# A change to a kernel

A Trainium2 kernel in raw Bass. Each change is traced through the code before it is run; then its result is given, and at the end why.

## The inputs

From the reference program:

~~~python
D_MODEL = 2048
BATCH = 1
SEQ = 256
DEPTH = 1
DEC_BATCH = 8
DEC_SEQ = 1
PAST_LEN = 2048
PAGE_SIZE = 128
HEAD_DIM = 128
N_HEADS = D_MODEL // HEAD_DIM
N_HEADS_SB = N_HEADS // 4
N_HEADS_MEM = 4
N_HEADS_DIL = N_HEADS - N_HEADS_SB - N_HEADS_MEM
W_DIL = N_HEADS_DIL * HEAD_DIM
W_SB = N_HEADS_SB * HEAD_DIM
W_MEM = N_HEADS_MEM * HEAD_DIM
PROJ_W = 3 * W_DIL + 3 * W_SB + W_MEM
DIL_PATTERNS = ((128, 1), (512, 4), (2048, 16))
WIN_MAX = max(w for w, _ in DIL_PATTERNS)
N_MEM = 256
D_FF = ((8 * D_MODEL // 3 + 255) // 256) * 256
ROPE_THETA = 10000.0
RMS_EPS = 1e-6
HALF_STEP = 0.5
Q_BLOCK = 128
ATTN_SCALE = HEAD_DIM ** -0.5
SB_BIAS_INIT = -6.0
POOL_NUM, POOL_DEN = 5, 4
kernel_name = 'hymba_dilated_stickbreak_memory_decoder_step'
~~~

The reference program's inputs, by name, type and shape:

~~~text
x_prompt: float32 [1, 256, 2048]
x_sample: float32 [8, 1, 2048]
mem_prompt: float32 [1, 256, 2048]
cache_win_k: float32 [1, 8, 2048, 8, 128]
cache_win_v: float32 [1, 8, 2048, 8, 128]
cache_sb_k: float32 [1, 160, 128, 4, 128]
cache_sb_v: float32 [1, 160, 128, 4, 128]
cache_mem_k: float32 [1, 8, 256, 4, 128]
cache_mem_v: float32 [1, 8, 256, 4, 128]
page_table: int32 [8, 16]
g_ffn1_pre: float32 [1, 2048]
w_ffn1_gu: float32 [1, 2048, 11264]
w_ffn1_down: float32 [1, 5632, 2048]
g_ffn1_post: float32 [1, 2048]
g_mix_pre: float32 [1, 2048]
w_in: float32 [1, 2048, 5120]
sb_bias: float32 [1, 4]
g_mem: float32 [1, 2048]
w_mem_kv: float32 [1, 2048, 1024]
g_out_a: float32 [1, 1024]
g_out_b: float32 [1, 512]
g_out_m: float32 [1, 512]
w_out: float32 [1, 2048, 2048]
g_mix_post: float32 [1, 2048]
g_ffn2_pre: float32 [1, 2048]
w_ffn2_gu: float32 [1, 2048, 11264]
w_ffn2_down: float32 [1, 5632, 2048]
g_ffn2_post: float32 [1, 2048]
~~~

## The kernel

This version passes the check below. Parts that the changes do not touch are left out, as marked.

~~~python
from contextlib import ExitStack
import numpy as np
import concourse.bass as bass
from concourse import mybir
F32 = mybir.dt.float32
F32R = mybir.dt.float32r
I32 = mybir.dt.int32
ACT = mybir.ActivationFunctionType
ALU = mybir.AluOpType
AX = mybir.AxisListType
P = 128
D_MODEL = 2048
SEQ = 256
DEC = 8
TOK = SEQ + DEC
# ... lines 16 to 18 left out
PAST = 2048
PAGE = 128
PAGES = PAST // PAGE
HD = 128
H_WIN, H_SB, H_MEM = 8, 4, 4
HEADS = H_WIN + H_SB + H_MEM
W_WIN, W_SB, W_MEM = H_WIN * HD, H_SB * HD, H_MEM * HD
N_MEM = 256
# ... lines 27 to 31 left out
AHEAD = 3
# ... lines 33 to 36 left out
CH_FFN2 = CH_OUT + 16
CH_END = CH_FFN2 + 12 * FF_STEPS
G_MEM, G_PRE1, G_POST1, G_PREM, G_OUT, G_POSTM, G_PRE2, G_POST2 = range(0, 128, 16)
IN_GROUPS = [0, 1, 6, 9, 2, 3, 7, 4, 5, 8]
KB, VA, VB = 8, 12, 20
WIN_PARTS = [(1920, 1, 128), (0, 16, 96), (1536, 4, 96)]
# ... lines 43 to 48 stand in the diff
    with ExitStack() as ctx:
        def sb(name, shape, dt=F32, where=ctx):
# ... lines 51 to 61 stand in the diff
        G = sb("G", [P, P])
        ident = sb("ident", [P, P])
        ones = sb("ones", [P, P])
        tri = sb("tri", [P, P])
        cosT = sb("cosT", [P, TOK])
        sinT = sb("sinT", [P, TOK])
        win_count = sb("win_count", [P, 2, SEQ])
        sb_mask = sb("sb_mask", [P, 2, SEQ])
# ... lines 70 to 72 left out
        bias = sb("bias", [P, H_SB])
        pages = sb("pages", [1, DEC * PAGES], I32)
        root = sb("root", [P, TOK])
        r_pre = sb("r_pre", [P, TOK])
        r_post = sb("r_post", [P, TOK])
        sq = sb("sq", [P, 2, TOK])
        acc = sb("acc", [P, 3, TOK])
        with ExitStack() as part:
            xh = sb("xh", [P, KT, TOK], F32R, part)
            xl = sb("xl", [P, KT, TOK], F32R, part)
# ... lines 83 to 89 stand in the diff
        xh_space = sb("xh_space", [P, 2 * KT * TOK])
        with ExitStack() as part:
            x_rows = sb("x_rows", [P, 2, D_MODEL], F32, part)
        with ExitStack() as part:
            qT = sb("qT", [P, HEADS, TOK], F32, part)
        y = sb("y", [P, KT, TOK])
        with ExitStack() as part:
# ... lines 97 to 100 left out
        with ExitStack() as part:
            mem_rows = sb("mem_rows", [P, 2, D_MODEL], F32, part)
            memvT = sb("memvT", [P, H_MEM, N_MEM], F32, part)
            mem_out = sb("mem_out", [P, 2, W_MEM], F32, part)
        with ExitStack() as part:
            sb("keys_half", [P, VA * TOK], F32, part)
            zt = sb("zt", [P, 512], F32, part)
# ... lines 108 to 113 stand in the diff
            gain_rows = sb("gain_rows", [P, P], F32, part)
        with ExitStack() as part:
            swap = sb("swap", [P, 8, TOK], F32, part)
        v_rows = sb("v_rows", [P, 2, 12 * HD])
        with ExitStack() as part:
            q_s = sb("q_s", [DEC, D_MODEL], F32, part)
        with ExitStack() as part:
            q_rows = sb("q_rows", [P, D_MODEL], F32, part)
        with ExitStack() as part:
            sm = sb("sm", [P, 2, 2, SEQ], F32, part)
            pT = sb("pT", [P, 2, 2, SEQ], F32, part)
        head_space = sb("head_space", [P, D_MODEL])
        zsb = sb("zsb", [P, PAGES, DEC, H_SB])
        zw = sb("zw", [P, DEC, 3, H_WIN])
        zm = sb("zm", [P, DEC, 2, H_MEM])
        zb = sb("zb", [P, 96])
        small = sb("small", [P, 6, 96])
# ... lines 131 to 136 stand in the diff
        first_loaded, const_loaded, rows_loaded, mem_loaded = sem("first_loaded"), sem("const_loaded"), sem("rows_loaded"), sem("mem_loaded")
        eps_ready = sem("eps_ready")
        gains_turned, gains_ready = sem("gains_turned"), sem("gains_ready")
        turned, turn_read = sem("turned"), sem("turn_read")
        NORMS = ["mem", "ffn1", "post1", "mix", "out_a", "out_b", "out_m", "postm", "ffn2", "post2"]
        PREPS = ["mem", "ffn1", "mix", "out", "ffn2"]
        squared = {s: sem(f"squared_{s}") for s in NORMS}
        summed = sem("summed")
        rooted = sem("rooted")
        r_ready = sem("r_ready")
        x_ready = {s: sem(f"x_ready_{s}") for s in ("mix", "out", "ffn2", "end")}
        xh_ready = {s: sem(f"xh_ready_{s}") for s in PREPS}
        xl_ready = {s: sem(f"xl_ready_{s}") for s in PREPS}
        g_done, u_done, d_done = ([sem(f"{n}_done{l}") for l in range(2)] for n in "gud")
        g_read, silu_done, gate_ready, u_read, hh_made, hl_made, y_added = (
            [sem(f"{n}{l}") for l in range(2)]
            for n in ("g_read", "silu_done", "gate_ready", "u_read", "hh_made", "hl_made", "y_added"))
        memp_done, memp_read = sem("memp_done"), sem("memp_read")
        mem_turned, mem_rows_made = sem("mem_turned"), sem("mem_rows_made")
        in_done, in_read = sem("in_done"), sem("in_read")
        out_done, out_read = sem("out_done"), sem("out_read")
        roped, dve_step, act_step, pool_step = sem("roped"), sem("dve_step"), sem("act_step"), sem("pool_step")
        q_turned, q_s_made, q_stored = sem("q_turned"), sem("q_s_made"), sem("q_stored")
        kv_turned, kv_rows_made, stored = sem("kv_turned"), sem("kv_rows_made"), sem("stored")
        q_loaded = [sem(f"q_loaded{i}") for i in range(2)]
        k_loaded = [sem(f"k_loaded{i}") for i in range(K_SLOTS)]
        v_loaded = [sem(f"v_loaded{i}") for i in range(V_SLOTS)]
        x_parked, x_back, kv_scaled, sample_sq = (sem(n) for n in ("x_parked", "x_back", "kv_scaled", "sample_sq"))
# ... lines 165 to 171 stand in the diff
        s_soft, s_spent, s_rem, s_arg, s_weight = (
            sem(n) for n in ("s_soft", "s_spent", "s_rem", "s_arg", "s_weight"))
        banks_open = sem("banks_open")
        mem_stored, y_stored = sem("mem_stored"), sem("y_stored")
        rows_stored = [sem(f"rows_stored{i}") for i in range(2)]
        sample_out = sem("sample_out")
        scored, s_free, a_made, e_made, p_made, b_done, c_made, pt_made, o_done, o_read = (
            sem(n) for n in ("scored", "s_free", "a_made", "e_made", "p_made", "b_done", "c_made", "pt_made",
                             "o_done", "o_read"))
        y_turned, y_rows_made = sem("y_turned"), [sem(f"y_rows_made{i}") for i in range(2)]
        def nth(name):
            return NORMS.index(name) + 1
# ... lines 184 to 187 left out
        def per_head(ap, n):
            return ap.rearrange("p (b h) -> p b h", h=n)
        def heads_first(ap):
            return ap.rearrange("p h b -> p b h")
        def over_heads(t, n):
            return t[:].rearrange("p (a t) -> p a t", a=1).to_broadcast([P, n, TOK])
        def take_rows(eng, r):
# ... lines 195 to 198 left out
            if r % 2 == 0:
                eng.activation(dst, src, ACT.Copy).then_inc(y_rows_made[0], 1)
# ... lines 201 to 204 left out
        def _(sp):
            def load_const(tile, src):
                sp.dma_start(tile, src).then_inc(const_loaded, 16)
# ... lines 208 to 211 left out
            for tile, src in ((gain_rows, gains), (ident, consts["ident"]), (ones, consts["ones"])):
# ... lines 213 to 252 left out
            def load_in(n):
                g, c = divmod(n, 4)
                if n < 40:
                    src, col = win_, IN_GROUPS[g]
                else:
                    src, col = wout, g - 10
                load_chunk(CH_IN + n, c, src[:, 4 * c:4 * c + 4, 512 * col:512 * col + 512])
            def load_tile(b, k, dst, done, pool, window, memory):
# ... lines 261 to 267 left out
                elif k < TILES_B - 1:
                    at, step, n = WIN_PARTS[k - PAGES // 2]
                    src = window[0][bass.ds(b, 1)][:, at:at + step * (n - 1) + 1:step]
                    sp.dma_start(dst[0:n], src.rearrange("a p h d -> p (a h d)")).then_inc(done, 32)
                else:
                    src = memory[0][bass.ds(b, 1)].rearrange("a (t p) h d -> p (a t) (h d)", p=P)
                    sp.dma_start(dst.rearrange("p (t n) -> p t n", t=2), src).then_inc(done, 32)
# ... lines 275 to 280 left out
            sp.wait_ge(squared["mix"], KT)
            sp.wait_ge(xl_ready["mix"], KT)
            sp.dma_start(x_park, xT[:].rearrange("p k t -> p (k t)")).then_inc(x_parked, 16)
            sp.wait_ge(const_loaded, 16 * 8)
            sp.wait_ge(q_stored, 16)
            sp.wait_ge(x_parked, 16)
            n = 16 + 6
            for b in range(DEC):
                for k in range(TILES_B):
                    if k == 0:
                        sp.wait_ge(k_used, b * TILES_B + PAGES // 2)
                        load_queries(b, H_WIN, H_SB, q_loaded[0])
                    if k == PAGES // 2:
                        sp.wait_ge(k_used, b * TILES_B + TILES_B)
                        load_queries(b, H_WIN + H_SB, H_MEM, q_loaded[1])
# ... lines 296 to 315 stand in the diff
            ffn(1, CH_FFN2)
            for r in range(12):
                t, q = r % 3, r // 3
                sp.wait_ge(y_rows_made[r % 2], r // 2 + 1)
                if t < 2:
                    dst, src = y_prompt[0, P * t:P * t + P, 512 * q:512 * q + 512], out_rows[:, t]
                else:
                    dst, src = y_sample[:, 0, 512 * q:512 * q + 512], out_rows_s
                sp.dma_start(dst, src[:, 512 * q:512 * q + 512]).then_inc(y_stored, 16)
            sp.wait_ge(y_stored, 16 * 12)
        @block.tensor
        def _(pe):
            def unit(v, slot, rh, rl, k0, bank, width, first, last, done=None, guard=None):
                pe.wait_ge(lo_made, v + 1)
                for j in range(4):
# ... lines 331 to 333 left out
                    for kk in range(2):
# ... lines 335 to 338 left out
                        mm = pe.matmul(out, w_lo, rh(k0 + kk), start=False, stop=last and kk == 1)
                    if last and j < 3:
                        mm.then_inc(done, 1)
                mm.then_inc(unit_used, 1)
            def group(v, width, bank, done, guard, ready=None):
# ... lines 344 to 348 left out
            def sum_partitions(name, bank, a=0, width=TOK):
                pe.wait_ge(squared[name], {"out_a": H_WIN, "out_b": H_SB, "out_m": H_MEM}.get(name, KT))
                pe.matmul(ps[bank][:, 0:width], ones[:], acc[:, a, 0:width], start=True, stop=True
                          ).then_inc(summed, 1)
# ... lines 353 to 355 left out
            for k in range(KT):
                if k >= 4:
                    pe.wait_ge(turn_read, k - 3)
                for t in range(2):
                    mm = pe.transpose(ps[k % 4][:, P * t:P * t + P], mem_rows[:, t, P * k:P * k + P], ident[:])
# ... lines 361 to 378 left out
            for i, src in enumerate((memkT, memvT)):
                for t in range(2):
                    for h in range(H_MEM):
                        mm = pe.transpose(ps[2 * i + t][:, P * h:P * h + P], src[:, h, P * t:P * t + P], ident[:])
# ... lines 383 to 441 left out
            for b in range(4):
                for h in range(4):
                    mm = pe.transpose(ps[4 + b][0:DEC, HD * h:HD * h + HD], qT[:, 4 * b + h, SEQ:TOK], ident[:])
# ... lines 445 to 452 left out
            for r in range(18):
# ... lines 454 to 456 left out
                for h in range(4):
                    src = kv[:, 4 * grp + h]
                    if t < 2:
                        mm = pe.transpose(out[:, HD * h:HD * h + HD], src[:, P * t:P * t + P], ident[:])
                    else:
                        mm = pe.transpose(out[0:DEC, HD * h:HD * h + HD], src[:, SEQ:TOK], ident[:])
# ... lines 463 to 467 left out
            for d in range(1, PAGES):
                w = (PAGES - d) * 32
                mm = pe.matmul(ps[5][:, 0:w], ones[:], spent[:, 512 - w:512], start=False, stop=d == PAGES - 1,
                               skip_group_check=True)
            mm.then_inc(s_rem, 1)
            pe.wait_ge(p_ready, 3)
            for c in range(3):
                pe.matmul(ps[4][:, 0:64], ones[:], zw[:, :, c, :], start=c == 0, stop=c == 2)
            for c in range(2):
                mm = pe.matmul(ps[4][:, 64:96], ones[:], zm[:, :, c, :], start=c == 0, stop=c == 1)
            mm.then_inc(den_done, 1)
            ORDER = list(range(HEADS))
            def score(i):
                h, bank = ORDER[i], i % 2
                if i >= 2:
                    pe.wait_ge(s_free if i - 2 < H_WIN + H_SB else e_made, i - 1)
                if H_WIN <= h < H_WIN + H_SB:
                    for t in range(2):
                        mm = pe.matmul(ps[bank][:, SEQ * t:SEQ * t + SEQ],
                                       kv[:, KB + h - H_WIN, P * t:P * t + P], qT[:, h, 0:SEQ],
                                       start=True, stop=True)
                else:
                    keys = kv[:, h, 0:SEQ] if h < H_WIN else memkT[:, h - H_WIN - H_SB]
                    for t in range(2):
                        mm = pe.matmul(ps[bank][:, SEQ * t:SEQ * t + SEQ], qT[:, h, P * t:P * t + P], keys,
                                       start=True, stop=True)
                mm.then_inc(scored, 1)
            def turn(i):
                h, bank = ORDER[i], 2 + i % 2
# ... lines 497 to 499 left out
                if H_WIN <= h < H_WIN + H_SB:
                    out = ps[bank]
                    pe.matmul(out[:, 0:SEQ], tri[:], spent[:, 0:SEQ], start=True, stop=False)
                    pe.matmul(out[:, 0:SEQ], ones[:], spent[:, SEQ:512], start=False, stop=True)
                    mm = pe.matmul(out[:, SEQ:512], tri[:], spent[:, SEQ:512], start=True, stop=True)
                else:
                    for kt in range(2):
                        for qt in range(2):
                            mm = pe.transpose(ps[bank][:, SEQ * kt + P * qt:SEQ * kt + P * qt + P],
# ... lines 509 to 517 stand in the diff
                        val = v_rows[:, kt, HD * h:HD * h + HD]
# ... lines 519 to 556 stand in the diff
            u_out = unit_of(CH_OUT)
            for g in range(4):
                def guard(j):
                    if g == 0:
                        pe.wait_ge(o_read, HEADS)
                    elif g == 1:
                        wait_one(j, rooted, nth("out_m"))
                    else:
                        pe.wait_ge(out_read, 4 * (g - 2) + j + 1)
                group(u_out + 8 * g, TOK, 4 * ((g + 1) % 2), out_done, guard, xl_ready["out"] if g == 0 else None)
            pe.wait_ge(out_read, 16)
            sum_partitions("postm", 0)
            ffn(1, CH_FFN2, "ffn2", lambda j: wait_one(j, rooted, nth("postm")), lambda j: None, lambda: None)
            pe.wait_ge(rooted, nth("post2"))
            for r in range(12):
# ... lines 572 to 576 left out
                for k in range(4):
                    src = xT[:, 4 * q + k]
                    if t < 2:
                        mm = pe.transpose(ps[r % 8][:, P * k:P * k + P], src[:, P * t:P * t + P], ident[:])
                    else:
                        mm = pe.transpose(ps[r % 8][0:DEC, P * k:P * k + P], src[:, SEQ:TOK], ident[:])
                mm.then_inc(y_turned, 1)
        @block.scalar
        def _(act):
# ... lines 586 to 597 left out
            def upper(name, k, ready, n, gain):
                act.wait_ge(ready, n)
                src = qT if name == "out" else xT
                width = N_MEM if name == "mem" else TOK
# ... lines 602 to 632 left out
            def ffn(l, base, name, ready, ready_n, gain, before):
# ... lines 634 to 654 left out
                with act.Fori(0, (FF_STEPS - 1) // 2) as pair:
                    i = pair * 2 + 1
                    for a in range(2):
                        at = u0 - 8 + 24 * a + AHEAD
# ... lines 659 to 713 left out
            for r in range(18):
                grp, t = r // 3, r % 3
                act.wait_ge(kv_turned, r + 1)
                if grp < 3 or t == 2:
                    slot = used % 2
# ... lines 719 to 774 left out
            def turned_weights(i):
                par = i % 2
                if is_sb(i):
# ... lines 778 to 780 left out
                    act.activation(pT[:, par].rearrange("p t q -> p (t q)"), low[:], ACT.Exp
                                   ).then_inc(s_weight, 1)
                    return
                act.wait_ge(c_made, i + 1)
                if i >= 2:
                    act.wait_ge(o_done, i - 1)
                act.activation(pT[:, par].rearrange("p t q -> p (t q)"), ps[2 + par][:], ACT.Copy
# ... lines 788 to 794 stand in the diff
                    exps(i + 1)
                turned_weights(i)
                if i + 1 < HEADS and is_sb(i + 1):
# ... lines 798 to 803 stand in the diff
            u_out = unit_of(CH_OUT)
            for slot in range(2):
                act.wait_ge(rows_stored[slot], 16 * 6)
            for c in range(8):
                for k in (2 * c, 2 * c + 1):
                    upper("out", k, x_ready["out"], k + 1, None)
# ... lines 810 to 822 left out
        def _(dve):
            steps = 0
            def step(ins):
                nonlocal steps
                ins.then_inc(dve_step, 1)
                steps += 1
            def settle():
                dve.wait_ge(dve_step, steps)
            def split(c, i=0, per=24):
# ... lines 832 to 837 left out
                dve.tensor_tensor(wl[:, c % UNIT_SLOTS], raw[:, (c // 2) % RAW_SLOTS, part],
                                  wh[:, c % UNIT_SLOTS].bitcast(F32), ALU.subtract).then_inc(lo_made, 1)
            def lower(name, k, gain):
                dve.wait_ge(xh_ready[name], k + 1)
                src = qT if name == "out" else xT
                width = N_MEM if name == "mem" else TOK
# ... lines 844 to 895 left out
            def ffn(l, base, name, gain, post_gain, then, bring_in=None):
# ... lines 897 to 937 left out
                with dve.Fori(0, (FF_STEPS - 1) // 2) as pair:
                    i = pair * 2 + 1
                    for a in range(2):
                        at = u0 - 8 + 24 * a
# ... lines 942 to 996 left out
            def sequence(b):
                dve.wait_ge(q_loaded[0], b * 16 + 16)
                for k in range(TILES_B):
                    slot = k % K_SLOTS
                    if k == PAGES // 2:
                        dve.wait_ge(q_loaded[1], b * 32 + 32)
                    dve.wait_ge(k_loaded[slot], b * (32 * TILES_B // K_SLOTS) + 32 * (k // K_SLOTS + 1))
                    def dot(n, at, q_head, col):
                        keys = k_cache[0:n, slot, at:at + HD]
                        return dve.tensor_tensor_reduce(keys, keys, q_rows[0:n, HD * q_head:HD * q_head + HD],
                                                        1.0, 0.0, ALU.mult, ALU.add, zb[0:n, col:col + 1])
                    if k < PAGES // 2:
                        for j in range(2):
                            for h in range(H_SB):
                                ins = dot(P, 512 * j + HD * h, H_WIN + h, 4 * (2 * k + j) + h)
                    elif k < TILES_B - 1:
                        part = k - PAGES // 2
                        for h in range(H_WIN):
                            ins = dot(WIN_PARTS[part][2], HD * h, h, 64 + 8 * part + h)
                    else:
                        for t in range(2):
                            for h in range(H_MEM):
                                ins = dot(P, 512 * t + HD * h, H_WIN + H_SB + h, 88 + 4 * t + h)
                    ins.then_inc(k_used, 1)
                dve.wait_ge(k_used, b * TILES_B + 2 * TILES_B)
                dve.tensor_copy(zsb[:, :, bass.ds(b, 1), :], zb[:, 0:64].rearrange(
                    "p (g b h) -> p g b h", g=PAGES, b=1)).then_inc(z_kept, 1)
                dve.tensor_copy(zw[:, bass.ds(b, 1)].rearrange("p b c h -> p (b c h)"), zb[:, 64:88]
                                ).then_inc(z_kept, 1)
                dve.tensor_copy(zm[:, bass.ds(b, 1)].rearrange("p b c h -> p (b c h)"), zb[:, 88:96]
                                ).then_inc(z_kept, 1)
                dve.wait_ge(z_kept, b * 3 + 3)
# ... lines 1029 to 1038 left out
            dve.tensor_tensor(per_head(small[:, 0, 0:64], H_WIN), heads_first(qT[:, 0:H_WIN, SEQ:TOK]),
                              heads_first(kv[:, 0:H_WIN, SEQ:TOK]), ALU.mult).then_inc(new_prod, 1)
# ... lines 1041 to 1054 left out
            for c in range(3):
                dve.tensor_tensor(zw[:, :, c, :], zw[:, :, c, :], top_w, ALU.subtract).then_inc(p_arg, 1)
            for c in range(2):
                dve.tensor_tensor(zm[:, :, c, :], zm[:, :, c, :], top_m, ALU.subtract).then_inc(p_arg, 1)
# ... lines 1059 to 1061 left out
            for c in range(3):
                dve.tensor_scalar(zw[:, :, c, :], zw[:, :, c, :], part_count[:, c:c + 1], None, ALU.mult
                                  ).then_inc(p_ready, 1)
            dve.wait_ge(s_rem, 1)
            dve.tensor_tensor(low[:], low[:], ps[5][:], ALU.subtract).then_inc(s_arg, 1)
            dve.wait_ge(den_done, 1)
            step(dve.scalar_tensor_tensor(out=small[:, 4, 0:64], in0=small[:, 3, 0:64], scalar=3.0,
                                          in1=ps[4][:, 0:64], op0=ALU.mult, op1=ALU.add))
            step(dve.tensor_copy(small[:, 4, 64:96], ps[4][:, 64:96]))
            step(dve.scalar_tensor_tensor(out=small[:, 5, 0:64], in0=small[:, 3, 0:64], scalar=3.0,
                                          in1=small[:, 5, 0:64], op0=ALU.mult, op1=ALU.mult))
            settle()
            step(dve.reciprocal(small[:, 4], small[:, 4]))
            dve.wait_ge(unit_used, unit_of(CH_IN + 40))
# ... lines 1076 to 1081 stand in the diff
                par = i % 2
                if is_sb(i):
                    dve.wait_ge(e_made, i + 1)
                    step(dve.scalar_tensor_tensor(out=spent[:], in0=zt[:], scalar=0.0, in1=soft[:], op0=ALU.max,
                                                  op1=ALU.add))
                    step(dve.scalar_tensor_tensor(out=low[:], in0=zt[:], scalar=0.0, in1=soft[:], op0=ALU.min,
                                                  op1=ALU.subtract))
                    settle()
                    dve.tensor_tensor(spent[:], spent[:], sb_mask[:].rearrange("p t s -> p (t s)"), ALU.mult
# ... lines 1091 to 1108 left out
                dve.tensor_scalar(mx[:, par, 2:4], mx[:, par, 0:2], -SCALE, None, ALU.mult).then_inc(a_made, 1)
            def second_pass(i):
                par = i % 2
                if is_sb(i):
                    dve.wait_ge(c_made, i + 1)
                    dve.tensor_tensor(low[:], low[:], ps[2 + par][:], ALU.subtract).then_inc(s_arg, 1)
                    dve.wait_ge(s_weight, 2 + i - H_WIN)
# ... lines 1116 to 1120 left out
                if i < H_WIN:
                    for t in range(2):
                        step(dve.tensor_tensor_reduce(sm[:, par, t], sm[:, par, t], win_count[:, t], 1.0, 0.0,
                                                      ALU.mult, ALU.add, mx[:, par, 4 + t:5 + t]))
                    settle()
                step(dve.reciprocal(mx[:, par, 4:6], mx[:, par, 4:6]))
                settle()
                for t in range(2):
                    ins = dve.tensor_scalar(sm[:, par, t], sm[:, par, t], mx[:, par, 4 + t:5 + t], None, ALU.mult)
                ins.then_inc(b_done, 1)
            first_pass(0)
            for i in range(HEADS):
                if i + 1 < HEADS and not is_sb(i + 1):
                    first_pass(i + 1)
# ... lines 1135 to 1148 stand in the diff
                                   qT[:, :, SEQ:TOK], qT[:, :, SEQ:TOK], ALU.mult))
            settle()
            for a, (h, n) in enumerate(((0, H_WIN), (H_WIN, H_SB), (H_WIN + H_SB, H_MEM))):
                dve.tensor_reduce(acc[:, a, SEQ:TOK], zt[:, DEC * h:DEC * (h + n)].rearrange(
                    "p (h b) -> p b h", b=DEC), AX.X, ALU.add).then_inc(sample_sq, 1)
            r_heads = (r_pre, r_post, r_out)
            for name, r in zip(("out_a", "out_b", "out_m"), r_heads):
                invert(name, r)
            dve.wait_ge(r_ready, nth("out_a"))
            dve.wait_ge(r_ready, nth("out_b"))
            dve.wait_ge(r_ready, nth("out_m"))
            dve.wait_ge(sample_out, 3)
            dve.wait_ge(o_read, HEADS)
            def normed(c):
                if c < 8:
                    for h in (2 * c, 2 * c + 1):
                        r = r_heads[0 if h < H_WIN else 1 if h < H_WIN + H_SB else 2]
                        dve.scalar_tensor_tensor(out=qT[:, h], in0=qT[:, h],
                                                 scalar=G[:, G_OUT + h:G_OUT + h + 1], in1=r[:],
                                                 op0=ALU.mult, op1=ALU.mult).then_inc(x_ready["out"], 1)
# ... lines 1169 to 1191 left out
        def _(pool):
            steps = 0
            def settled(ins):
                nonlocal steps
                ins.then_inc(pool_step, 1)
                steps += 1
                pool.wait_ge(pool_step, steps)
            def squares(name, src, tiles, ready, a=0, width=TOK, before=None):
                if before is not None:
                    pool.wait_ge(summed, nth(before))
                for n, k in enumerate(tiles):
                    ready(k)
                    x = src[:, k, 0:width]
                    if n == 0:
                        pool.tensor_tensor(acc[:, a, 0:width], x, x, ALU.mult).then_inc(squared[name], 1)
                        continue
                    settled(pool.tensor_tensor(sq[:, k % 2, 0:width], x, x, ALU.mult))
                    pool.wait_ge(squared[name], n)
                    pool.tensor_tensor(acc[:, a, 0:width], acc[:, a, 0:width], sq[:, k % 2, 0:width], ALU.add
                                       ).then_inc(squared[name], 1)
                pool.wait_ge(squared[name], len(tiles))
            def add_square(name, k, before):
                if k == 0:
                    pool.wait_ge(summed, nth(before))
                pool.wait_ge(sq_made[name], k + 1)
                if k == 0:
                    pool.tensor_copy(acc[:, 0], sq[:, 0]).then_inc(squared[name], 1)
                else:
                    pool.wait_ge(squared[name], k)
                    pool.tensor_tensor(acc[:, 0], acc[:, 0], sq[:, k % 2], ALU.add).then_inc(squared[name], 1)
            def update(name, before=None):
                for k in range(KT):
                    pool.wait_ge(y_scaled[name], k + 1)
                    pool.tensor_tensor(xT[:, k], xT[:, k], y[:, k], ALU.add).then_inc(x_ready[name], 1)
                    if before is not None and k >= 1:
                        add_square(name, k - 1, before)
                if before is not None:
# ... lines 1229 to 1234 stand in the diff
            pool.memset(y[:], 0.0).then_inc(y_added[0], 16)
            squares("ffn1", xT, tiles, lambda k: pool.wait_ge(turn_read, KT + k + 1), before="mem")
            pool.wait_ge(mem_rows_made, 4)
            for t in range(2):
                store(nmk_p[0, 0, P * t:P * t + P].rearrange("s h d -> s (h d)"), mem_out[:, t], mem_stored)
                store(nmv_p[0, 0, P * t:P * t + P].rearrange("s h d -> s (h d)"), memv[:, t], mem_stored)
            def ffn(l):
                with pool.Fori(0, FF_STEPS) as s:
                    for j in range(4):
                        pool.wait_ge(silu_done[l], s * 4 + (j + 1))
                        pool.tensor_tensor(gate[:, j], gate[:, j], r_pre[:], ALU.mult).then_inc(gate_ready[l], 1)
# ... lines 1246 to 1251 left out
            def split(c, i=0):
                pool.wait_ge(hi_made, i * 16 + (c + 1))
                part = slice(2 * (c % 2), 2 * (c % 2) + 2)
                pool.tensor_tensor(wl[:, c % UNIT_SLOTS], raw[:, (c // 2) % RAW_SLOTS, part],
                                   wh[:, c % UNIT_SLOTS].bitcast(F32), ALU.subtract).then_inc(lo_made, 1)
            def scale_kv(g, block):
                for j in range(4):
                    pool.wait_ge(in_read, g * 4 + (j + 1))
                    x = kv[:, bass.ds(block + j, 1)].rearrange("p a t -> p (a t)")
                    pool.tensor_tensor(x, x, r_pre[:], ALU.mult).then_inc(kv_scaled, 1)
# ... lines 1262 to 1278 left out
            for r in range(18):
                grp, t = r // 3, r % 3
                dst_p, dst_s, col = ((nwk_p, nwk_s, 0), (nwk_p, nwk_s, 4), (nsk_p, nsk_s, 0),
                                     (nwv_p, nwv_s, 0), (nwv_p, nwv_s, 4), (nsv_p, nsv_s, 0))[grp]
                if t < 2:
                    dst = dst_p[0, 0, P * t:P * t + P, col:col + 4].rearrange("s h d -> s (h d)")
                else:
                    dst = dst_s[0, :, 0, col:col + 4].rearrange("s h d -> s (h d)")
                pool.wait_ge(kv_rows_made, r + 1)
                if grp < 3 or t == 2:
                    store(dst, rows[0:(P if t < 2 else DEC), used % 2], rows_stored[used % 2])
                    used += 1
                else:
# ... lines 1292 to 1301 stand in the diff
            update("ffn2", "postm")
            pool.memset(y[:], 0.0).then_inc(y_added[1], 16)
            ffn(1)
            for k in range(KT):
                add_square("post2", k, "ffn2")
            update("end")
# ... lines 1308 to 1310 left out
def shape_constants():
    f = np.float32
    p = np.arange(P)
    inv_freq = np.power(f(10000.0), -np.arange(HD // 2, dtype=f) / f(HD // 2))
    pos = np.concatenate([np.arange(SEQ), np.full(DEC, PAST)]).astype(f)
# ... lines 1316 to 1321 left out
    before = (s.T < q.T).astype(f)
    parts = np.zeros((P, 3), f)
    for c, (at, step, n) in enumerate(WIN_PARTS):
# ... lines 1325 to 1336 left out
def kernel(x_prompt, x_sample, mem_prompt, cache_win_k, cache_win_v, cache_sb_k, cache_sb_v,
# ... lines 1338 to 1346 left out
    def given(name, a):
        a = _np.ascontiguousarray(a)
        arrays[name] = a
        return nc.dram_tensor(name, a.shape, _mybir.dt.from_np(a.dtype), kind="ExternalInput").ap()
# ... lines 1351 to 1370 left out
~~~

## The check

Each version is built for the chip and then run in the instruction-level simulator with its race detector on. The run must end, and the outputs must be finite and agree with the reference within bounds. A version can fail by a data race, a semaphore race, a deadlock, NaN or inf, wrong values, a read of memory that it has not written, or a refusal by the build. The simulator fills memory that was never written with NaN and refuses most reads of bytes that still belong to an earlier tile.

## Change 1, to the kernel above

~~~diff
--- before.py
+++ after.py
@@ -43,6 +43,23 @@
 TILES_B = PAGES // 2 + 3 + 1
 K_SLOTS = 4
 V_SLOTS = 6
+SPLIT_SLOTS = 3
+V_TILES = DEC * TILES_B
+SHARE = 7
+def sum_of(tile, j):
+    b, k = divmod(tile, TILES_B)
+    if k < PAGES // 2:
+        return 4 * b, k == 0 and j == 0, k == PAGES // 2 - 1 and j == 1
+    if k < TILES_B - 1:
+        return 4 * b + 1 + j, k == PAGES // 2, k == TILES_B - 2
+    return 4 * b + 3, j == 0, j == 1
+def tile_rows(tile):
+    k = tile % TILES_B
+    return WIN_PARTS[k - PAGES // 2][2] if PAGES // 2 <= k < TILES_B - 1 else P
+def sums_ended(tile):
+    return [sum_of(tile, j)[0] for j in range(2) if tile >= 0 and sum_of(tile, j)[2]]
+def share(i):
+    return range(min(SHARE * i, V_TILES), min(SHARE * (i + 1), V_TILES))
 def decoder_step(nc, x_prompt, x_sample, mem_prompt, win_k, win_v, sb_k, sb_v, mem_k, mem_v, page_table,
                  gains, w_gu, w_down, w_in, sb_bias, w_mem_kv, w_out, consts, outs):
     (y_prompt, y_sample, nwk_p, nwv_p, nsk_p, nsv_p, nmk_p, nmv_p, nwk_s, nwv_s, nsk_s, nsv_s) = outs
@@ -51,11 +68,19 @@
             return where.enter_context(nc.sbuf_tensor(name, shape, dt))
         def sem(name):
             return ctx.enter_context(nc.semaphore(name))
+        with ExitStack() as part:
+            sb("first_chunks", [P, 2, 4, 512], F32, part)
+            vh = [sb(f"vh{i}", [P, 1024], F32R, part) for i in range(2)]
+            vl = [sb(f"vl{i}", [P, 1024], F32R, part) for i in range(2)]
         raw = sb("raw", [P, RAW_SLOTS, 4, 512])
         wh = sb("wh", [P, UNIT_SLOTS, 2, 512], F32R)
         wl = sb("wl", [P, UNIT_SLOTS, 2, 512], F32R)
         with ExitStack() as part:
             k_cache = sb("k_cache", [P, K_SLOTS, 1024], F32, part)
+        with ExitStack() as part:
+            weights = sb("weights", [P, 2 * TILES_B, DEC, 8], F32R, part)
+            sums = sb("sums", [8, 3, 512], F32, part)
+            vl.append(sb("vl2", [P, 1024], F32R, part))
         xT = sb("xT", [P, KT, TOK])
         memkT = sb("memkT", [P, H_MEM, N_MEM])
         memv = sb("memv", [P, 2, W_MEM])
@@ -83,7 +108,9 @@
         with ExitStack() as part:
             v_cache = sb("v_cache", [P, V_SLOTS, 1024], F32, part)
             rows = sb("rows", [P, 2, 512], F32, part)
-            mask_far = sb("mask_far", [P, 2, SEQ], F32, part)
+            vh.append(sb("vh2", [P, 1024], F32R, part))
+        with ExitStack() as part:
+            o_rows = sb("o_rows", [DEC, 2, D_MODEL], F32, part)
         with ExitStack() as part:
             out_rows = sb("out_rows", [P, 2, D_MODEL], F32, part)
             out_rows_s = sb("out_rows_s", [DEC, D_MODEL], F32, part)
@@ -108,6 +135,7 @@
             soft = sb("soft", [P, 512], F32, part)
             low = sb("low", [P, 512], F32, part)
             spent = sb("spent", [P, 512], F32, part)
+            mask_far = sb("mask_far", [P, 2, SEQ], F32, part)
         kv = sb("kv", [P, 24, TOK])
         with ExitStack() as part:
             xs_rows = sb("xs_rows", [DEC, D_MODEL], F32, part)
@@ -131,6 +159,7 @@
         mx = sb("mx", [P, 2, 6])
         ps = [ctx.enter_context(nc.psum_tensor(f"ps{i}", [P, 512], F32)) for i in range(8)]
         q_scratch = nc.dram_tensor("q_scratch", (DEC, D_MODEL), F32, kind="Internal").ap()
+        o_scratch = nc.dram_tensor("o_scratch", (DEC, 4, 2, 4 * 512), F32, kind="Internal").ap()
         x_park = nc.dram_tensor("x_park", (P, KT * TOK), F32, kind="Internal").ap()
         w_loaded = [sem(f"w_loaded{i}") for i in range(RAW_SLOTS)]
         hi_made, lo_made, unit_used = sem("hi_made"), sem("lo_made"), sem("unit_used")
@@ -165,7 +194,11 @@
         UPDATES = ["mix", "ffn2", "end"]
         y_scaled = {s: sem(f"y_scaled_{s}") for s in UPDATES}
         sq_made = {s: sem(f"sq_made_{s}") for s in ("post1", "mix", "postm", "ffn2", "post2")}
-        k_used, v_used, z_kept = sem("k_used"), sem("v_used"), sem("z_kept")
+        k_used, z_kept = sem("k_used"), sem("z_kept")
+        weight_hi, weight_lo = sem("weight_hi"), sem("weight_lo")
+        vh_made, vl_made, v_weighed = sem("vh_made"), sem("vl_made"), sem("v_weighed")
+        sum_taken, sum_stored = sem("sum_taken"), [sem(f"sum_stored{i}") for i in range(3)]
+        o_loaded, o_joined, o_turned = sem("o_loaded"), sem("o_joined"), sem("o_turned")
         new_prod, new_score = sem("new_prod"), sem("new_score")
         top_part, top_all, p_arg, p_exp, p_ready, den_done = (
             sem(n) for n in ("top_part", "top_all", "p_arg", "p_exp", "p_ready", "den_done"))
@@ -296,20 +329,30 @@
                         load_queries(b, 0, H_WIN, q_loaded[1])
                     sp.wait_ge(k_used, (b + 1) * TILES_B + k - K_SLOTS + 1)
                     load_tile(b, k, k_cache[:, k % K_SLOTS], k_loaded[k % K_SLOTS], sb_k, win_k, mem_k)
-                    if k % 4 == 3 and n < 44:
+                    if k % 4 == 3 and n < 42:
                         load_in(n)
                         n += 1
             sp.wait_ge(unit_used, unit_of(CH_IN + 40))
             def load_values(b, first):
                 for k in range(0, TILES_B, 3):
                     if not (first and k < V_SLOTS):
-                        sp.wait_ge(v_used, b * TILES_B + (k + 2 - V_SLOTS + 1))
+                        sp.wait_ge(vl_made, b * TILES_B + (k + 2 - V_SLOTS + 1))
                     for kk in (k + 1, k, k + 2):
                         load_tile(b, kk, v_cache[:, kk % V_SLOTS], v_loaded[kk % V_SLOTS], sb_v, win_v, mem_v)
             load_values(0, True)
             with sp.Fori(1, DEC) as b:
                 load_values(b, False)
-            sp.wait_ge(k_used, (DEC + 1) * TILES_B)
+            for i in range(3):
+                sp.wait_ge(sum_stored[i], 16 * len(range(i, 4 * DEC, 3)))
+            sp.wait_ge(vl_made, V_TILES)
+            for h in range(4):
+                for part in range(2):
+                    at = 512 * h + HD * h
+                    sp.dma_start(o_rows[:, part].rearrange("b (g h c) -> b g h c", g=4, h=4)[:, :, h],
+                                 o_scratch[:, :, part, at:at + HD]).then_inc(o_loaded, 16)
+            sp.wait_ge(v_weighed, V_TILES)
+            for n in range(42, 44):
+                load_in(n)
             sp.dma_start(xT[:].rearrange("p k t -> p (k t)"), x_park).then_inc(x_back, 16)
             for n in range(44, 56):
                 load_in(n)
@@ -509,9 +552,9 @@
                                               sm[:, i % 2, qt, P * kt:P * kt + P], ident[:])
                 mm.then_inc(c_made, 1)
             def weigh(i):
-                h, bank = ORDER[i], 4 + i % 2
-                if i >= 2:
-                    pe.wait_ge(o_read, i - 1)
+                h = ORDER[i]
+                if i >= 1:
+                    pe.wait_ge(o_read, i)
                 pe.wait_ge(pt_made, i + 1)
                 for kt in range(2):
                     if h < H_WIN + H_SB:
@@ -519,38 +562,41 @@
                     else:
                         at = HD * (h - H_WIN - H_SB)
                         val = memv[:, kt, at:at + HD]
-                    mm = pe.matmul(ps[bank][:, 0:SEQ], val, pT[:, i % 2, kt], start=kt == 0, stop=kt == 1)
+                    mm = pe.matmul(ps[4][:, 0:SEQ], val, pT[:, i % 2, kt], start=kt == 0, stop=kt == 1)
                 mm.then_inc(o_done, 1)
             pe.wait_ge(kv_rows_made, 18)
             score(0)
             score(1)
             pe.wait_ge(banks_open, 1)
-            def sequence(b):
-                for k in range(TILES_B):
-                    slot = k % V_SLOTS
-                    pe.wait_ge(v_loaded[slot], 32 * ((b * TILES_B + k) // V_SLOTS + 1))
-                    if k < PAGES // 2:
-                        cols = [(P, 512 * j + HD * h, 64 + 4 * b + h, zsb[:, 2 * k + j, b, h:h + 1])
-                                for j in range(2) for h in range(H_SB)]
-                    elif k < TILES_B - 1:
-                        part = k - PAGES // 2
-                        n = WIN_PARTS[part][2]
-                        cols = [(n, HD * h, 8 * b + h, zw[0:n, b, part, h:h + 1]) for h in range(H_WIN)]
-                    else:
-                        cols = [(P, 512 * t + HD * h, 96 + 4 * b + h, zm[:, b, t, h:h + 1])
-                                for t in range(2) for h in range(H_MEM)]
-                    for i, (n, at, col, weight) in enumerate(cols):
-                        mm = pe.matmul(ps[7][:, col:col + 1], v_cache[0:n, slot, at:at + HD], weight,
-                                       start=b == 0 and k == 0 and i == 0, stop=True, skip_group_check=True)
-                    mm.then_inc(v_used, 1)
-            pe.wait_ge(s_weight, 1)
+            def weigh_values(tile):
+                b, k = divmod(tile, TILES_B)
+                n, slot = tile_rows(tile), tile % SPLIT_SLOTS
+                pe.wait_ge(vl_made, tile + 1)
+                for j in range(2):
+                    number, first, last = sum_of(tile, j)
+                    if first and number >= 3:
+                        pe.wait_ge(sum_taken, number - 2)
+                    out = ps[5 + number % 3]
+                    part = slice(512 * j, 512 * j + 512)
+                    pe.matmul(out[0:8, :], weights[0:n, 2 * k + j, b], vh[slot][0:n, part],
+                              start=first, stop=False, skip_group_check=True)
+                    mm = pe.matmul(out[0:4, :], weights[0:n, 2 * k + j, b, 0:4], vl[slot][0:n, part],
+                                   start=False, stop=last, skip_group_check=True)
+                mm.then_inc(v_weighed, 1)
+            pe.wait_ge(weight_lo, 5)
             for i in range(HEADS):
                 turn(i)
                 if i + 2 < HEADS:
                     score(i + 2)
-                if i % 2 == 0:
-                    sequence(i // 2)
+                for tile in share(i):
+                    weigh_values(tile)
                 weigh(i)
+            pe.wait_ge(sum_taken, 4 * DEC)
+            pe.wait_ge(o_joined, 1)
+            for h in range(HEADS):
+                mm = pe.transpose(ps[5][:, DEC * h:DEC * h + DEC], o_rows[:, 0, HD * h:HD * h + HD],
+                                  ident[0:DEC, 0:DEC])
+            mm.then_inc(o_turned, 1)
             pe.wait_ge(sample_sq, 3)
             for i, name in enumerate(("out_a", "out_b", "out_m")):
                 sum_partitions(name, i, a=i)
@@ -788,7 +834,29 @@
                                ).then_inc(pt_made, 1)
             def take_output(i):
                 act.wait_ge(o_done, i + 1)
-                act.activation(qT[:, i, 0:SEQ], ps[4 + i % 2][:, 0:SEQ], ACT.Copy).then_inc(o_read, 1)
+                act.activation(qT[:, i, 0:SEQ], ps[4][:, 0:SEQ], ACT.Copy
+                               ).then_inc(o_read, 1)
+            def upper_values(tile):
+                act.wait_ge(v_loaded[tile % V_SLOTS], 32 * (tile // V_SLOTS + 1))
+                if tile >= SPLIT_SLOTS:
+                    act.wait_ge(v_weighed, tile - SPLIT_SLOTS + 1)
+                n, slot = tile_rows(tile), tile % SPLIT_SLOTS
+                act.activation(vh[slot][0:n], v_cache[0:n, tile % V_SLOTS], ACT.Copy).then_inc(vh_made, 1)
+            def take_sums(tile):
+                for number in sums_ended(tile):
+                    act.wait_ge(v_weighed, tile + 1)
+                    if number >= 3:
+                        act.wait_ge(sum_stored[number % 3], 16 * (number // 3))
+                    act.activation(sums[:, number % 3], ps[5 + number % 3][0:8, :], ACT.Copy
+                                   ).then_inc(sum_taken, 1)
+            act.wait_ge(s_weight, 1)
+            act.activation(weights[:, 0:PAGES, :, 0:4], zsb[:], ACT.Copy).then_inc(weight_hi, 1)
+            act.wait_ge(p_ready, 3)
+            for c in range(3):
+                act.activation(weights[:, PAGES + 2 * c:PAGES + 2 * c + 2, :, 0:4],
+                               zw[:, :, c].rearrange("p b (a h) -> p a b h", a=2), ACT.Copy).then_inc(weight_hi, 1)
+            act.activation(weights[:, PAGES + 6:PAGES + 8, :, 0:4], zm[:].rearrange("p b t h -> p t b h"), ACT.Copy
+                           ).then_inc(weight_hi, 1)
             exps(0)
             for i in range(HEADS):
                 if i + 1 < HEADS and not is_sb(i + 1):
@@ -798,6 +866,12 @@
                     exps(i + 1)
                 if i >= 1:
                     take_output(i - 1)
+                for tile in share(i):
+                    upper_values(tile)
+                    take_sums(tile - 2)
+                    if tile == V_TILES - 1:
+                        take_sums(tile - 1)
+                        take_sums(tile)
             take_output(HEADS - 1)
             for i, (name, n) in enumerate((("out_a", W_WIN), ("out_b", W_SB), ("out_m", W_MEM))):
                 take_root(name, i, n, ("mix", "out_a", "out_b")[i])
@@ -1076,6 +1150,13 @@
             step(dve.tensor_scalar(mask_far[:].rearrange("p t s -> p (t s)"),
                                    win_count[:].rearrange("p t s -> p (t s)"), 0.5, FAR, ALU.is_lt, ALU.mult))
             settle()
+            for i, (at, n, z) in enumerate(
+                    [(0, PAGES, zsb[:])]
+                    + [(PAGES + 2 * c, 2, zw[:, :, c].rearrange("p b (a h) -> p a b h", a=2)) for c in range(3)]
+                    + [(PAGES + 6, 2, zm[:].rearrange("p b t h -> p t b h"))]):
+                dve.wait_ge(weight_hi, i + 1)
+                dve.tensor_tensor(weights[:, at:at + n, :, 4:8], z, weights[:, at:at + n, :, 0:4].bitcast(F32),
+                                  ALU.subtract).then_inc(weight_lo, 1)
             dve.memset(mx[:], 0.0).then_inc(banks_open, 1)
             dve.wait_ge(banks_open, 1)
             def first_pass(i):
@@ -1135,14 +1216,25 @@
                 second_pass(i)
                 if i + 1 < HEADS and is_sb(i + 1):
                     first_pass(i + 1)
-            dve.wait_ge(v_used, DEC * TILES_B)
-            step(dve.tensor_tensor(small[:, 5, 0:64], small[:, 5, 0:64], ps[7][:, 0:64], ALU.add))
+                for tile in share(i):
+                    dve.wait_ge(vh_made, tile + 1)
+                    n, slot = tile_rows(tile), tile % SPLIT_SLOTS
+                    dve.tensor_tensor(vl[slot][0:n], v_cache[0:n, tile % V_SLOTS], vh[slot][0:n].bitcast(F32),
+                                      ALU.subtract).then_inc(vl_made, 1)
+                if i == HEADS - 2:
+                    dve.wait_ge(o_loaded, 16 * 8)
+                    dve.tensor_tensor(o_rows[:, 0], o_rows[:, 0], o_rows[:, 1], ALU.add).then_inc(o_joined, 1)
+            dve.wait_ge(o_turned, 1)
+            o_all = ps[5][:, 0:HEADS * DEC].rearrange("p (h b) -> p h b", b=DEC)
+            step(dve.tensor_tensor(per_head(small[:, 5, 0:64], H_WIN), per_head(small[:, 5, 0:64], H_WIN),
+                                   heads_first(o_all[:, 0:H_WIN]), ALU.add))
             settle()
             dve.tensor_tensor(heads_first(qT[:, 0:H_WIN, SEQ:TOK]), per_head(small[:, 5, 0:64], H_WIN),
                               per_head(small[:, 4, 0:64], H_WIN), ALU.mult).then_inc(sample_out, 1)
-            dve.tensor_copy(heads_first(qT[:, H_WIN:H_WIN + H_SB, SEQ:TOK]), per_head(ps[7][:, 64:96], H_SB)
+            dve.tensor_copy(qT[:, H_WIN:H_WIN + H_SB, SEQ:TOK], o_all[:, H_WIN:H_WIN + H_SB]
                             ).then_inc(sample_out, 1)
-            dve.tensor_tensor(heads_first(qT[:, H_WIN + H_SB:HEADS, SEQ:TOK]), per_head(ps[7][:, 96:128], H_MEM),
+            dve.tensor_tensor(heads_first(qT[:, H_WIN + H_SB:HEADS, SEQ:TOK]),
+                              heads_first(o_all[:, H_WIN + H_SB:HEADS]),
                               per_head(small[:, 4, 64:96], H_MEM), ALU.mult).then_inc(sample_out, 1)
             dve.wait_ge(sample_out, 3)
             step(dve.tensor_tensor(zt[:, 0:HEADS * DEC].rearrange("p (h b) -> p h b", b=DEC),
@@ -1229,6 +1321,25 @@
                     add_square(name, KT - 1, before)
             def store(dst, src, s=stored):
                 pool.dma_start(dst, src).then_inc(s, 16)
+            def store_sum(number):
+                pool.wait_ge(sum_taken, number + 1)
+                b, group = number // 4, (2, 0, 1, 3)[number % 4]
+                pool.dma_start(o_scratch[b, group].rearrange("a (h n) -> (a h) n", h=4), sums[:, number % 3]
+                               ).then_inc(sum_stored[number % 3], 16)
+            def head_square(name, a, h, n):
+                pool.wait_ge(o_read, h + 1)
+                x = qT[:, h, 0:SEQ]
+                if n == 0:
+                    if a == 0:
+                        pool.wait_ge(summed, nth("mix"))
+                    pool.tensor_tensor(acc[:, a, 0:SEQ], x, x, ALU.mult).then_inc(squared[name], 1)
+                    return
+                settled(pool.tensor_tensor(sq[:, h % 2, 0:SEQ], x, x, ALU.mult))
+                pool.wait_ge(squared[name], n)
+                pool.tensor_tensor(acc[:, a, 0:SEQ], acc[:, a, 0:SEQ], sq[:, h % 2, 0:SEQ], ALU.add
+                                   ).then_inc(squared[name], 1)
+                if h in (H_WIN - 1, H_WIN + H_SB - 1):
+                    pool.wait_ge(squared[name], n + 1)
             tiles = list(range(KT))
             squares("mem", xT, tiles, lambda k: pool.wait_ge(turn_read, k + 1), width=N_MEM)
             pool.wait_ge(turned, 2 * KT)
@@ -1292,10 +1403,19 @@
                     store(dst, v_rows[:, t, 512 * (grp - 3):512 * (grp - 3) + 512])
             pool.wait_ge(top_part, 2)
             pool.partition_all_reduce(small[:, 2], small[:, 1], P, bass.bass_isa.ReduceOp.max).then_inc(top_all, 1)
-            for a, (name, hs) in enumerate((("out_a", range(0, 8)), ("out_b", range(8, 12)),
-                                            ("out_m", range(12, 16)))):
-                squares(name, qT, list(hs), lambda k: pool.wait_ge(o_read, k + 1), a=a, width=SEQ,
-                        before="mix" if a == 0 else None)
+            for i in range(HEADS):
+                for tile in share(i):
+                    for number in sums_ended(tile - 2):
+                        store_sum(number)
+                    if tile == V_TILES - 1:
+                        for number in sums_ended(tile - 1) + sums_ended(tile):
+                            store_sum(number)
+                if i < H_WIN:
+                    head_square("out_a", 0, i, i)
+                elif i < H_WIN + H_SB:
+                    head_square("out_b", 1, i, i - H_WIN)
+                else:
+                    head_square("out_m", 2, i, i - H_WIN - H_SB)
             for k in range(KT):
                 add_square("postm", k, "out_m")
             pool.wait_ge(x_back, 16)
~~~

### Trace

1. The diff, hunk by hunk.
- Constants: `SPLIT_SLOTS = 3`, `V_TILES = 8*12 = 96`, `SHARE = 7`; helpers `sum_of`, `tile_rows`, `sums_ended`, `share`.
- SBUF: `vh0/1`, `vl0/1` alias `raw` behind `first_chunks`; `weights`, `sums`, `vl2` alias the start of `xT`; `vh2` follows `rows`; `o_rows` aliases `v_cache`; `mask_far` moves behind `spent`.
- DRAM `o_scratch`; `v_used` is replaced by new semaphores.
- SP: `n < 42`; value loads wait `vl_made`; eight `o_rows` loads; chunks 42, 43 and the `xT` reload wait `v_weighed`.
- PE: `weigh` uses `ps[4]` only; `weigh_values` uses `ps[5..7]`; transposes into `ps[5]`.
- ACT: `upper_values`, `take_sums`, five `weights` copies.
- DVE: low weights, `vl`, the `o_rows` join at `i == HEADS - 2`, reads of `ps[5]`.
- POOL: `store_sum` and `head_square` interleaved.

2. Shares. Share 0 is tiles 0–6, share 7 is 49–55, share 13 is `range(91, 96)`, shares 14 and 15 are empty. Sums end at tile 12b+7 (number 4b), 12b+10 (4b+1, 4b+2) and 12b+11 (4b+3): 32 in all, which matches `sum_taken >= 4 * DEC`. SP waits `sum_stored` for 11, 11 and 10 stores, the counts of numbers 0–31 by residue mod 3.

3. Per-head order. PE runs turn(i), score(i+2), share(i), weigh(i). ACT runs exps(i+1), turned_weights(i), take_output(i−1), share(i); when head i+1 is an sb head, exps(i+1) comes after turned_weights(i). DVE runs second_pass(i), then share(i). Can the tile pipeline lock? `upper_values(t)` needs `v_weighed >= t-2`; DVE needs `vh_made >= t+1`; PE needs `vl_made >= t+1`. For t = 7, ACT needs tile 4, which PE weighed in share 0, and ACT reaches share 1 after take_output(0), which needs weigh(0), after PE's share 0. Each wait points to a lower tile or an earlier head. turn(i+1) needs second_pass(i+1), which follows DVE's share(i), whose `vh` waits ACT meets without turn(i+1).

4. PE's bank wait `sum_taken >= number - 2`. Number 3 starts at tile 11 and needs sum 0, taken in ACT's trip for tile 9. Number 4 at tile 12 needs sum 1, taken in trip 12 after `upper_values(12)` (`v_weighed >= 10`), itself needing `v_weighed >= 11`; tile 10 is done by then. Numbers 5 and 6 at tile 20 need sums 2 and 3 (trips 12, 13). Number 31 at tile 95 needs sum 28 (ended at 91, trip 93). No cycle here, and banks 5+n%3 are reused only after their copy.

5. POOL. `take_sums` waits `sum_stored[n%3] >= 16*(n//3)`, the store of n−3. POOL stores sums in the same trips as ACT takes them; its share(i) follows `head_square(i-1)`, which waits `o_read >= i`. ACT posts that in take_output(i−1) before its own share(i). For number 3 (trip 13, share 1) the store of sum 0 is POOL's trip 9 in share 1, needing `o_read >= 1` and `sum_taken >= 1`, both earlier on ACT. One store per semaphore is in flight, since the next on it follows that wait through `sum_taken`.

6. SP value loads. Group k waits `vl_made >= 12b + k - 3`. For b = 0, k = 6: tiles 6, 7, 8 need `vl_made >= 3`, freeing slots 0–2; ACT's read precedes through `vh_made`. For b = 1, k = 0: tiles 12–14 need 9, covering tiles 6–8. For b = 7, k = 9: tiles 93–95 need 90. The slots are free and the waits point backwards.

7. The tail. DVE after share(14) waits `o_loaded >= 128`. SP needs all stores: POOL's share 13 needs `o_read >= 13` and `sum_taken` up to 32, which ACT posts in trip 95 once `v_weighed >= 96`; PE weighs tile 95 in head 13. All lies in head 13, so DVE resumes, and second_pass(15) lets PE finish before `o_joined`. `o_rows` overwrites `v_cache` only after `vl_made >= 96`. The transposes into `ps[5]` follow `sum_taken >= 32`, and DVE reads after `o_turned`.

8. Aliases. `weights` (6144 B), `sums` (6144 B) and `vl2` (4096 B) total 16384 B, inside `xT` (16·264·4 = 16896 B). The park read of `xT` precedes the key loads (`x_parked`), hence the scores and `s_weight`. The reload follows `v_weighed >= 96` and all `sum_stored`. `vh0/1`, `vl0/1` occupy bytes 16384–32767 of `raw`, slots 2 and 3 of 8 KiB; the deferral of chunks 42, 43 fits that mapping, but `RAW_SLOTS` and `load_chunk` are left out. The last splits of those slots precede `unit_used >= unit_of(CH_IN + 40)`, which SP waits before any value load. `mask_far` ends at 12·1056 + 5·2048 = 22912 B of `kv`, inside the `VA` blocks; DVE rewrites it after `den_done`, which PE issues after the `kv` transposes, and matmuls complete in order per the Trainium skill page "TensorE: Matmul & The Clock Gate".

9. Banks at first use. `ps[5]` is read by DVE's `low - ps[5]` and `ps[4]` by the `den_done` steps, all before `settle()`, then `weight_lo` and `banks_open`, which PE waits. `ps[4]` reuse: weigh(i) waits `o_read >= i`. The removed `s_weight` wait reappears on ACT and reaches PE through `weight_lo >= 5`. ACT's `zm` copy waits `s_weight >= 1` and `p_ready >= 3`; whether `p_ready >= 3` covers the exp of `zm` depends on lines 1059–1061, left out.

10. Partial rows. WIN parts 1 and 2 have n = 96. `vh`, `vl` and the matmul operands are cut to `[0:n]`. The `weights` copies, however, read `zw[:, :, c]` on all 128 partitions. DVE's `tensor_copy` of `zb[:, 64:88]` and the denominator matmul `ones[:], zw[:, :, c, :]` already write and read all 128, with `part_count` masking, so those rows are written and finite values reach only unused `weights` rows.

11. Accumulation. Each sum has its own bank; `start=first` clears it, the [0:8] write sets the quadrant's bits, and the [0:4] matmul adds. The Trainium skill page "PSUM — Partial Sum Buffer" states bits per quadrant and column with data of inactive partitions untouched, so rows 4–7 keep lo·vh. For memory tiles j = 0 starts and j = 1 ends the same bank.

12. Indices. Row h of part a is read at `512*h + 128*h` of the 2048-wide row, i.e. row h, columns of head h. Groups: number%4 = 0 (sb) goes to 2, 1 and 2 (win halves) to 0 and 1, 3 to 3, so `o_rows` runs heads 0–15. `weights` index 2k+j: sb pages 0–15, win 16+2c+half, memory 22+t. The `small` views are (b h), matched by `heads_first(o_all)`. Both hi and lo rows are added by the join.

13. Operands. Each DVE op has at most one PSUM input; matmul operands are both F32R with M = 8 or 4 and N = 512; the transpose has 8 partitions against `ident[0:8, 0:8]`. The Trainium skill does not say whether float32r limits M. `head_square` keeps the `summed` wait and closes each group before `sq` is reused; the last group is covered by PE's `squared` wait.

14. Weighing. No cycle, unordered access or index error follows from the printed lines. The riskiest new access is the reuse of `raw` slots by `vh`/`vl` and chunks 42, 43, closed by `sp.wait_ge(v_weighed, V_TILES)`; the `o_rows` overwrite is closed by `vl_made >= V_TILES`. The forecast is a pass, with residual risk in left-out lines and the float32r matmul shapes.

Verdict before the run: it passes the check (chance of passing: 66 in 100).

### Result

The version passed the check.

## Why change 1 passed

A near version failed with a data race:

~~~text
PsumBankConflict: PSUM bank conflict (core 0): PE WRITE(ps4) and the earlier Activation READ(ps4) both use PSUM bank 4, partitions 0-31, and nothing orders them: the earlier instruction is Activation instruction #798 and engine PE is only synchronized with Activation instructions through #797.
Prior Instruction I-13221 : ACT Activation wait:S[o_done]>=14 out=[dt.float32@qT_set+3432:[[4224, 128], [1, 256]]] in=[dt.float32@ps4_set+256:[[512, 128], [1, 256]], 0, 1, 0] func=ActivationFunctionType.Copy  update:S[o_read]++1
[cut]
~~~

From that version to this one:

~~~diff
--- before.py
+++ after.py
@@ -553,7 +553,7 @@
                 mm.then_inc(c_made, 1)
             def weigh(i):
-                h, half = ORDER[i], slice(SEQ * (i % 2), SEQ * (i % 2) + SEQ)
-                if i >= 2:
-                    pe.wait_ge(o_read, i - 1)
+                h = ORDER[i]
+                if i >= 1:
+                    pe.wait_ge(o_read, i)
                 pe.wait_ge(pt_made, i + 1)
                 for kt in range(2):
@@ -563,5 +563,5 @@
                         at = HD * (h - H_WIN - H_SB)
                         val = memv[:, kt, at:at + HD]
-                    mm = pe.matmul(ps[4][:, half], val, pT[:, i % 2, kt], start=kt == 0, stop=kt == 1)
+                    mm = pe.matmul(ps[4][:, 0:SEQ], val, pT[:, i % 2, kt], start=kt == 0, stop=kt == 1)
                 mm.then_inc(o_done, 1)
             pe.wait_ge(kv_rows_made, 18)
@@ -835,5 +835,5 @@
             def take_output(i):
                 act.wait_ge(o_done, i + 1)
-                act.activation(qT[:, i, 0:SEQ], ps[4][:, SEQ * (i % 2):SEQ * (i % 2) + SEQ], ACT.Copy
+                act.activation(qT[:, i, 0:SEQ], ps[4][:, 0:SEQ], ACT.Copy
                                ).then_inc(o_read, 1)
             def upper_values(tile):
~~~

The change gives `ps[5..7]` to the value sums, so the head outputs, which used to alternate over `ps[4 + i % 2]`, now share one bank. That shared bank is where the near version broke. The old wait, `pe.wait_ge(o_read, i - 1)`, left the copy of head i−1 unordered with weigh(i). That was safe before because the two heads sat in different banks.

The near version kept that wait and alternated column halves, `ps[4][:, half]`. Its message names the ACT copy that waits `o_done >= 14`, which is `take_output(13)`, reading `ps4` at offset 256. The message is cut before the PE instruction, but the code leaves only weigh(14): it waited `o_read >= 13`, which covers heads 0–12 only, while weigh(15) waits for 14 copies. Up to head 13 the `vl_made` waits of share(i) had already ordered weigh(i) after `take_output(i - 1)`; share 14 is empty.

The Trainium skill page "PSUM — Partial Sum Buffer" states the rule. Two engines on the same bank and quadrant collide even at disjoint columns, and the colliding read can return wrong data. The message agrees with it.

This version has `if i >= 1: pe.wait_ge(o_read, i)`, so weigh(14) waits for 14 copies, head 13's among them. In the other direction, `act.wait_ge(o_done, i + 1)` orders each copy after its matmuls. The tighter wait closes no cycle, because `take_output(i - 1)` waits `o_done >= i`, which PE posts in weigh(i−1), and the ACT steps ahead of it in that trip wait on nothing that PE issues after turn(i).

The trace in hindsight. Step 9 decided it: "`ps[4]` reuse: weigh(i) waits `o_read >= i`" is the line the near version lacked. Step 14 ranked the `raw` alias as the riskiest access instead.

Two steps hold a false statement, and neither changes the verdict. Step 8 places `mask_far` inside the `VA` blocks, but those end at byte 20·1056 = 21120 of `kv`, and `mask_far` runs from 20864 to 22912, mostly in the `VB` blocks. Step 3 says turn(i+1) needs second_pass(i+1); for the sb heads it is the reverse, since `second_pass` there waits on `c_made`, which `turn` posts.

Step 8 rested on left-out lines: `RAW_SLOTS`, `load_chunk` and `KT`. Step 9 left open whether `p_ready >= 3` covers the exp of `zm`. Step 10 took the rows of `zb` past 96 as written, which depends on unprinted lines.

The pass settles these for the simulator. It also shows that the build accepts float32r matmuls with M = 8 and 4. Their behaviour on the chip: not run.

To carry over. When a change folds two alternating PSUM banks into one, check that each matmul into that bank waits for the previous engine read of it. Splitting the columns into halves does not separate the accesses, so a wait one head behind is no longer enough.
